# A change to a kernel

A Trainium2 kernel in Tile. Each change is traced through the code before it is run; then its result is given, and at the end why.

## The inputs

From the reference program:

~~~python
D_MODEL = 1024
BATCH = 1
SEQ = 256
DEPTH = 2
CTX_LEN = 256
GRID_W = 64
EPS = 1e-6
F32 = jnp.float32
HY_WIDTH = D_MODEL // 2
HY_ORDER = 2
HY_IN = (HY_ORDER + 1) * HY_WIDTH
HY_SHORT = 3
HY_BANDS = 16
HY_EMB = 2 * HY_BANDS + 1
HY_HIDDEN = 64
HY_DECAY_SLOW = -math.log(1e-2) / 1.5
HY_DECAY_FAST = -math.log(1e-2) / 0.3
HEAD_DIM = 64
N_Q_HEADS = (D_MODEL // 2) // HEAD_DIM
N_KV_HEADS = N_Q_HEADS // 4
Q_PER_KV = N_Q_HEADS // N_KV_HEADS
ATTN_WIDTH = N_Q_HEADS * HEAD_DIM
KV_WIDTH = N_KV_HEADS * HEAD_DIM
IN_EVEN = HY_IN + ATTN_WIDTH + 2 * KV_WIDTH
MIX_EVEN = HY_WIDTH + ATTN_WIDTH
ROPE_THETA = 10000.0
Q_BLOCK = 128
D_FF = 256 * ((8 * D_MODEL // 3 + 255) // 256)
S5_WIDTH = D_MODEL
S5_GROUP = 16
S5_GROUPS = S5_WIDTH // S5_GROUP
S5_STATE = 64
S5_DT_MIN = 1e-3
S5_DT_MAX = 1e-1
N_EXPERTS = 8
TOP_K = 2
D_FF_EXPERT = 7 * D_MODEL // 2
N_EVEN = (DEPTH + 1) // 2
N_ODD = DEPTH // 2
kernel_name = 'hybrid_hyena_gqa_s5_moe_dit'
~~~

The reference program's inputs, by name, type and shape:

~~~text
x: float32 [1, 256, 1024]
c: float32 [1, 1024]
ctx: float32 [1, 256, 1024]
c_ctx: float32 [1024]
ada_w: float32 [2, 1024, 6144]
ada_b: float32 [2, 6144]
norm_mix_pre: float32 [2, 1024]
norm_mix_post: float32 [2, 1024]
norm_ffn_pre: float32 [2, 1024]
norm_ffn_post: float32 [2, 1024]
ev_w_in: float32 [1, 1024, 2304]
ev_hy_conv_w: float32 [1, 3, 1536]
ev_hy_conv_b: float32 [1, 1536]
ev_hy_f_w1: float32 [1, 33, 64]
ev_hy_f_b1: float32 [1, 64]
ev_hy_f_w2: float32 [1, 64, 64]
ev_hy_f_b2: float32 [1, 64]
ev_hy_f_wout: float32 [1, 64, 2048]
ev_hy_freq: float32 [1, 64]
ev_hy_skip: float32 [1, 2, 512]
ev_q_norm: float32 [1, 64]
ev_k_norm: float32 [1, 64]
ev_w_out: float32 [1, 1024, 1024]
ev_ffn_w_gate: float32 [1, 1024, 2816]
ev_ffn_w_up: float32 [1, 1024, 2816]
ev_ffn_w_down: float32 [1, 2816, 1024]
od_w_in: float32 [1, 1024, 1024]
od_s5_lambda_re: float32 [1, 2, 64, 64]
od_s5_lambda_im: float32 [1, 2, 64, 64]
od_s5_log_step: float32 [1, 2, 64]
od_s5_b_re: float32 [1, 2, 64, 64, 16]
od_s5_b_im: float32 [1, 2, 64, 64, 16]
od_s5_c_re: float32 [1, 2, 64, 16, 64]
od_s5_c_im: float32 [1, 2, 64, 16, 64]
od_s5_d: float32 [1, 1024]
od_glu_w_a: float32 [1, 1024, 1024]
od_glu_w_b: float32 [1, 1024, 1024]
od_router: float32 [1, 1024, 8]
od_moe_w_gate: float32 [1, 8, 1024, 3584]
od_moe_w_up: float32 [1, 8, 1024, 3584]
od_moe_w_down: float32 [1, 8, 3584, 1024]
~~~

## The kernel

This version passes the check below. Parts that the changes do not touch are left out, as marked.

~~~python
import math
from contextlib import ExitStack
import numpy as np
import concourse.bass as bass
import concourse.tile as tile
from concourse import mybir
F32 = mybir.dt.float32
F32R = mybir.dt.float32r
BF16 = mybir.dt.bfloat16
I32 = mybir.dt.int32
AF = mybir.ActivationFunctionType
OP = mybir.AluOpType
AX = mybir.AxisListType
PSUM = bass.MemoryType.PSUM
P = 128
D = 1024
KD = D // P
TOK = 512
EPS = 1e-6
FF = 2816
NFT = FF // P
NE = 8
FFE = 3584
def build(tc, A, out, stages=("s0", "mix0", "ffn0", "mix1", "moe"), dbg=None):
    nc = tc.nc
    V, S, G, T, SY = nc.vector, nc.scalar, nc.gpsimd, nc.tensor, nc.sync
    dbg = dbg or {}
    es = ExitStack()
    def open_pool(st, name, bufs=1, space=None, side=None):
        kw = {"reuse_waits": "tile"}
        if space is not None:
            kw["space"] = space
        if side is not None:
            kw["side"] = side
        return st.enter_context(tc.tile_pool(name=name, bufs=bufs, **kw))
# ... lines 36 to 41 left out
    W_ = {"first": []}
    def open_w(st, name, raw, hl):
        W_["p"] = open_pool(st, name, 1, side="right")
        W_["hl"] = hl
        W_["ring"] = [lambda: W_["p"].tile([P, 2048], F32, tag="w", name="w", bufs=raw)] * raw
    open_w(es, "wp", 4, 4)
    apool = open_pool(es, "ada", side="right")
    def bank(name, tag="b", n=None):
        return W_["ps"].tile([P, 512], F32, tag=tag, name=name, bufs=n or W_["n"])
    def fbank(name):
        return psf.tile([P, 512], F32, tag="f", name=name, bufs=1)
    def open_ps(st, name, n):
        W_["ps"] = open_pool(st, name, 1, PSUM)
        W_["n"] = n
    def dump(name, ap):
        if name in dbg:
            SY.dma_start(dbg[name], ap)
    fill = []
    def step(n=1, jobs=fill):
        while n > 0 and jobs:
            try:
                next(jobs[0])
                n -= 1
            except StopIteration:
                jobs.pop(0)
    def drain():
        step(1 << 30)
    cpk = cp.tile([P, 712], F32, name="cpk")
# ... lines 70 to 76 left out
    cnd = hp.tile([32, P], F32, tag="hH", name="cnd")
# ... lines 78 to 84 left out
    rows = hp.tile([P, P], F32, tag="hL", name="rows")
    V.memset(rows, 0.0)
    epsc = cp.tile([P, 1], F32, name="epsc")
    V.memset(epsc, EPS)
    S.activation(cnd[0:16], cnd[0:16], AF.Silu)
    scol = cp.tile([P, KD, 32], F32, name="scol")
# ... lines 91 to 94 left out
    fqc = cp.tile([P, 3], F32, name="fqc")
    V.tensor_copy(fqc, pc[:, 16:19])
    cols = cp.tile([P, P], F32, name="cols")
# ... lines 98 to 101 left out
    def prow(r, n, src, w=P):
        G.dma_start(rows[r:r + n, 0:w], src)
    def param_cols():
        pc = fbank("pc")
        T.transpose(pc[:, 0:P], rows, ident)
        V.tensor_copy(cols, pc[:, 0:P])
    def tok_src(t):
        a = A["ctx"] if t < 2 else A["x"]
        return a[0, (t % 2) * P:(t % 2 + 1) * P, :]
    def raw_tile():
        if W_["first"]:
            return W_["first"].pop(0)()
        W_["ring"].append(W_["ring"].pop(0))
        return W_["ring"][-1]()
    def more_raw(*tiles):
        W_["ring"][:0] = [lambda t=t: t for t in tiles]
    def kload(w2d, k0, c0, n):
        nk = 2048 // n
        w = raw_tile()
        SY.dma_start(w.rearrange("p (k c) -> p k c", k=nk),
                     w2d[k0 * P:(k0 + nk) * P, c0:c0 + n].rearrange("(k p) c -> p k c", p=P))
        return w
    def wsplit(w, n=2048, eng=None):
        hl = []
        for i in range(2):
            h = W_["p"].tile([P, 1024], F32R, tag="wh", name="wh", bufs=W_["hl"])
            l = W_["p"].tile([P, 1024], F32R, tag="wl", name="wl", bufs=W_["hl"])
# ... lines 129 to 133 left out
        def get(o, n):
            h, l = hl[o // 1024]
            o %= 1024
            return h[:, o:o + n], l[:, o:o + n]
        return get
    def mm3(b, aH, aL, bH, bL, start, stop):
        T.matmul(b, aH, bH, start=start, stop=False)
        T.matmul(b, aL, bH, start=False, stop=False)
        T.matmul(b, aH, bL, start=False, stop=stop)
    def sqrt_table(after):
        d = sm.tile([P, 1], F32, tag="sqt", name="sqt")
        S.activation(d, after, AF.Sqrt, scale=0.0, bias=epsc)
    def split_to(h, l, src, eng=None):
        S.activation(h, src, AF.Copy)
        (eng or V).tensor_tensor(l, src, h.bitcast(F32), op=OP.subtract)
    def rsqrt_(ss, n, inv_n, name):
        v = sm.tile([P, n], F32, tag="rv%d" % n, name="rv")
        y = sm.tile([P, n], F32, tag=name, name="ry")
        q = sm.tile([P, n], F32, tag="rq%d" % n, name="rq")
        S.activation(q, ss, AF.Sqrt, scale=inv_n, bias=epsc)
        V.tensor_scalar(v, ss, inv_n, EPS, OP.mult, OP.add)
        V.reciprocal(y, q)
        V.tensor_tensor(q, y, y, op=OP.mult)
        V.scalar_tensor_tensor(q, q, -0.5, v, OP.mult, OP.mult)
        V.scalar_tensor_tensor(y, q, 1.5, y, OP.add, OP.mult)
        return y
    adr = tc.dram_tile([2, 2, 6 * D], F32, name="adr")
    acol = {}
    def ada_pair(layer, p):
        rb = apool.tile([P, 512], F32, tag="adb", name="adb")
        ac = cp.tile([P, 16, 2], F32, tag="ac%d%d" % (layer, p), name="acol")
# ... lines 165 to 168 left out
        if p > 0:
            gb = apool.tile([P, 512], F32, tag="adg", name="adg")
# ... lines 171 to 175 left out
        b = psa.tile([P, 512], F32, tag="a", name="adp", bufs=1)
# ... lines 177 to 196 left out
    def row_load(tp, src, tag):
        r = tp.tile([P, D], F32, tag=tag, name="row")
        S.dma_start(r, src.to_broadcast([P, D]))
        return r
    def gate_rows(layer, chunk, tp, streams=(0, 1)):
        return [row_load(tp, adr[layer, s:s + 1, chunk * D:(chunk + 1) * D], "grow%d" % s) for s in streams]
    def mod_cols(layer, chunk, gain_col):
        def col(c):
            o = (c % 2) * KD
            return acol[layer, c // 2][:, o:o + KD, :]
        Gc = cp.tile([P, KD, 2], F32, tag="mg%d%d" % (layer, chunk), name="mg")
        V.scalar_tensor_tensor(Gc, col(chunk + 1), 1.0, gain_col.unsqueeze(2).to_broadcast([P, KD, 2]),
                               OP.add, OP.mult)
        return Gc, col(chunk)
    def h_tiles(pool):
        return [pool.tile([P, KD, TOK], F32R, tag=t_, name=t_) for t_ in ("hH", "hL")]
    def prenorm(t, x_, xs, mod, h2, tp, perm=False):
        hH, hL = h2
        s = t // 2
        ss = sm.tile([P, 1], F32, tag="pss", name="pss")
        sq = tp.tile([P, D], BF16, tag="sq", name="sq")
# ... lines 218 to 222 left out
        for kh in range(2):
            b = bank("ptr")
            ht = tp.tile([P, 4, P], F32, tag="ht", name="ht", bufs=2)
# ... lines 226 to 247 left out
    def prenorm_all(mod, h2, tp, perm=False):
        for t in range(4):
            x_ = tp.tile([P, D], F32, tag="xs", name="xs", bufs=2)
            S.dma_start(x_, tok_src(t) if cur[0] is None else xd[cur[0]][t])
            for _ in prenorm(t, x_, x_, lambda: mod, h2, tp, perm):
                pass
    def boundary(t, x_, b2, rowg, mod, h2, tp, perm=False, store=None):
        postnorm(x_, b2, rowg, tp)
        if store is not None:
            SY.dma_start(store, x_)
        yield
        xs = tp.tile([P, D], F32, tag="xs", name="xs", bufs=2)
        yield from prenorm(t, x_, xs, lambda: mod, h2, tp, perm)
    def token_major(hH, hL, W, c0, cb_=None):
        bs = [bank("tm") for _ in range(4)]
        for u in range(2):
            get = wsplit(kload(W, 4 * u, c0, 512))
            for t in range(4):
                for kk in range(4):
                    k = 4 * u + kk
                    mm3(bs[t], hH[:, k, t * P:(t + 1) * P], hL[:, k, t * P:(t + 1) * P],
                        *get(kk * 512, 512), k == 0, k == KD - 1)
                if cb_ is not None:
                    cb_()
        return bs
    xd = [tc.dram_tile([4, P, D], F32, name="xd%d" % i) for i in range(3)]
    cur = [None]
    def xload(tp, ts=(0, 1, 2, 3)):
        xr = tp.tile([P, len(ts), D], F32, tag="xr", name="xr")
        for i, t in enumerate(ts):
            S.dma_start(xr[:, i, :], tok_src(t) if cur[0] is None else xd[cur[0]][t])
        return xr
    def xstore(xr, i, ts=(0, 1, 2, 3)):
        for j, t in enumerate(ts):
            SY.dma_start(xd[i][t], xr[:, j, :])
        cur[0] = i
    def postnorm(x_, b2, rowg, tp, ss=None, tmt=None, out_=None):
        if ss is None:
            ss = [None, None]
        tms = []
        for h in range(2):
            if ss[h] is None:
                ss[h] = sumsq(b2[h], tp, "Sel" if out_ else "psq")
        for h in range(2):
            tm = tmt() if tmt else tp.tile([P, 512], F32, tag="ptm", name="ptm", bufs=2)
            V.tensor_tensor(tm, b2[h], rowg[:, h * 512:(h + 1) * 512], op=OP.mult)
            tms.append(tm)
        s1 = sm.tile([P, 1], F32, tag="qs1", name="qs1")
        V.tensor_tensor(s1, ss[0], ss[1], op=OP.add)
        r = rsqrt_(s1, 1, 1.0 / D, "prs")
        for h in range(2):
            cs = slice(h * 512, (h + 1) * 512)
            V.scalar_tensor_tensor(x_[:, cs], tms[h], r, x_[:, cs], OP.mult, OP.add)
            if out_ is not None:
                (SY, S)[h].dma_start(out_[:, cs], x_[:, cs])
    def sumsq(b, tp, tag="psq"):
        ss = sm.tile([P, 1], F32, tag="qss", name="qss", bufs=4)
        sq = tp.tile([P, 512], BF16, tag=tag, name="psq", bufs=1)
        S.activation(sq, b, AF.Square, accum_out=ss)
        return ss
    NG = 64
# ... lines 309 to 312 left out
    TWO_PI = 2.0 * math.pi
    C1 = float(np.float32(6.28125))
    C2 = float(np.float32(TWO_PI - 6.28125))
    PI_LO = float(np.float32(3.1415925))
    MAGIC = 12582912.0
    def reduce_angle(a, n):
        V.tensor_scalar(n, a, 1.0 / TWO_PI, MAGIC, OP.mult, OP.add)
        V.tensor_scalar(n, n, -MAGIC, None, OP.add)
        V.scalar_tensor_tensor(a, n, -C1, a, OP.mult, OP.add)
        V.scalar_tensor_tensor(a, n, -C2, a, OP.mult, OP.add)
        V.tensor_scalar(a, a, PI_LO, -PI_LO, OP.min, OP.max)
    def s5_prep():
        with tc.tile_pool(name="s5c", bufs=1) as pc_, ExitStack() as es5:
            PEt = pc_.tile([P, 3, NG, 8], F32, name="PEt")
            PFt = pc_.tile([P, 3, NG, 8], F32, name="PFt")
            co = pc_.tile([P, 2, NG], F32, name="co")
            Kf = pc_.tile([P, NG, 16], F32, name="Kf")
            Kb = pc_.tile([P, NG, 16], F32, name="Kb")
            with tc.tile_pool(name="s5a", bufs=1) as pa:
                def small(nm):
                    return pa.tile([64, P], F32, tag=nm, name=nm)
# ... lines 334 to 337 left out
                dt = pa.tile([64, 2], F32, name="dt")
# ... lines 339 to 352 left out
                q4 = pa.tile([64, 4, P], F32, name="q4")
# ... lines 354 to 375 left out
                pw = pa.tile([P, 2, NG, 9], F32, name="pw")
# ... lines 377 to 379 left out
                u1 = pa.tile([P, NG, 4], F32, name="u1")
                u2 = pa.tile([P, NG, 4], F32, name="u2")
                def cmul(dst, x_, y_, w):
                    xr_, xi_ = x_
                    yr_, yi_ = y_
                    a_, b_ = u1[:, :, 0:w], u2[:, :, 0:w]
                    V.tensor_tensor(a_, xr_, yr_, op=OP.mult)
                    V.tensor_tensor(b_, xi_, yi_, op=OP.mult)
                    V.tensor_tensor(dst[0], a_, b_, op=OP.subtract)
                    V.tensor_tensor(a_, xr_, yi_, op=OP.mult)
                    V.tensor_tensor(b_, xi_, yr_, op=OP.mult)
                    V.tensor_tensor(dst[1], a_, b_, op=OP.add)
                def pws(lo, hi, bc=None):
                    r = [pw[:, i, :, lo:hi] for i in range(2)]
                    return r if bc is None else [x.to_broadcast([P, NG, bc]) for x in r]
# ... lines 395 to 397 left out
                lv = pa.tile([P, 5, 2, NG, 1], F32, name="lv")
# ... lines 399 to 402 left out
                ax = pa.tile([P, 5, 2, NG, 2], F32, name="ax")
# ... lines 404 to 416 left out
            pb_ = es5.enter_context(tc.tile_pool(name="s5b", bufs=1))
            Cz = pc_.tile([P, 2, 256], F32, name="Cz")
            G.memset(Cz, 0.0)
            for g8 in range(8):
                gs = slice(g8 * 8, g8 * 8 + 8)
                crow = pb_.tile([P, 2, P], F32, tag="crow", name="crow")
                bb = pb_.tile([P, 2, 8, 16], F32, tag="bb", name="bb")
# ... lines 424 to 432 left out
                C4 = pb_.tile([P, 4, 8, 16], F32, tag="C4", name="C4")
# ... lines 434 to 441 left out
                B4 = pb_.tile([P, 4, 8, 16], F32, tag="B4", name="B4")
                w_ = pb_.tile([P, 2, 8, 16], F32, tag="w_", name="w_")
# ... lines 444 to 452 left out
                for gh in range(2):
# ... lines 454 to 456 left out
                    def tab(t, r):
                        return t[:, r, g4, :].unsqueeze(3).to_broadcast(sh4)
                    def vec(x, r):
                        return x[:, r, l4, :].unsqueeze(2).to_broadcast(sh4)
                    ET = pb_.tile([P, 2, 4, 8, 16], F32, tag="ET", name="ET", bufs=2)
                    tm = pb_.tile([P, 4, 8, 16], F32, tag="etm", name="etm")
# ... lines 463 to 468 left out
                    def et(r, g):
                        return ET[:, r, g].rearrange("p j k -> p (j k)")
                    e_ = pb_.tile([P, 4, 256], F32, tag="e_", name="e_")
# ... lines 472 to 477 left out
                    ks = pb_.tile([P, P], F32, tag="ks", name="ks")
                    S.activation(ks, kb[:, 0:P], AF.Copy)
                    for g2 in range(2):
                        b = W_["ps"].tile([P, 512], F32, tag="s5", name="s5e", bufs=2)
# ... lines 482 to 490 left out
                    F_ = pb_.tile([P, 4, 2, 8, 16], F32, tag="F_", name="F_")
                    tm = pb_.tile([P, 4, 8, 16], F32, tag="etm", name="etm")
# ... lines 493 to 500 left out
            with tc.tile_pool(name="s5d", bufs=1) as pd:
                tm = pd.tile([P, NG, 16], F32, name="dtm")
                kz_ = pd.tile([P, NG, 16], F32, name="kz0")
# ... lines 504 to 514 left out
    def hid(ft):
        i = ft // 8
        if i not in hids:
            hids[i] = hp.tile([P, 8, TOK], F32, tag=("hH", "hL")[i], name="hid")
        return hids[i][:, ft % 8, :]
    Fg, Fu, Fd = A["ev_ffn_w_gate"][0], A["ev_ffn_w_up"][0], A["ev_ffn_w_down"][0]
    def ffn_act(b, sg, act, f, tp):
        if act:
            sg = tp.tile([P, 512], F32, tag="sg", name="sg", bufs=2)
            S.activation(sg, b, AF.Silu)
            return sg
        V.tensor_tensor(hid(f), b, sg, op=OP.mult)
    def ffn_first(h2, tp, tag):
        hH, hL = h2
# ... lines 529 to 541 left out
    if "mix0" in stages:
        es0, es1, esB = ExitStack(), ExitStack(), ExitStack()
        open_ps(esB, "psB", 6)
        if True:
            mk = open_pool(es0, "mk")
            dH = mk.tile([P, 2048], F32R, name="dftH")
            dL = mk.tile([P, 2048], F32R, name="dftL")
            fwd = [d[:, 0:1024].rearrange("p (k f) -> p k f", k=2) for d in (dH, dL)]
            inv = [d[:, 1024:2048].rearrange("p (k t) -> p k t", k=4) for d in (dH, dL)]
            KA = mk.tile([P, 2, 1024], F32, name="KA")
            KZ = mk.tile([P, 2, 1024], F32, name="KZ")
            KB = mk.tile([P, 1024], F32, name="KB")
# ... lines 554 to 556 left out
            zT = fp.tile([33, 256], F32, name="zT")
            SY.dma_start(zT, A["k_z"])
            w1 = fp.tile([33, 2, 64], F32, name="w1")
            S.dma_start(w1[:, 0, :], A["ev_hy_f_w1"][0])
            V.tensor_copy(w1[:, 1, :], w1[:, 0, :])
            w2 = fp.tile([64, 2, 64], F32, name="w2")
# ... lines 563 to 569 left out
            dec = fp.tile([P, 2, 2, 512], F32, name="dec")
            G.dma_start(dec, A["k_dec"].rearrange("p (t w c) -> p t w c", t=2, w=2))
            xs0 = pn.tile([P, 4, D], F32, name="xs0")
# ... lines 573 to 583 left out
            fb = fp.tile([P, 2], F32, name="fb")
            V.tensor_tensor(fb, fqc[:, 1:3], fq.to_broadcast([P, 2]), op=OP.mult)
            def sin_layer(pre, j):
                a = fp.tile([P, 256], F32, tag="sa", name="sa")
                n = fp.tile([P, 256], F32, tag="sn", name="sn")
                h = fp.tile([P, 256], F32, tag="sh%d" % j, name="sh")
                V.tensor_scalar(a, pre, fq, fb[:, j:j + 1], OP.mult, OP.add)
                reduce_angle(a, n)
                S.activation(h, a, AF.Sin)
                return h
# ... lines 594 to 600 left out
            h2s = fp.tile([P, 256], F32R, name="h2s")
            S.activation(h2s, h2, AF.Copy)
            V.tensor_tensor(h2s[64:128], h2[64:128], h2s[64:128].bitcast(F32), op=OP.subtract)
            sg = fp.tile([P, 2, 1024], F32, name="sg")
            df = fp.tile([P, 2, 1024], F32, name="df")
            for t in range(2):
                for o in range(2):
                    bs = [bank("f3") for _ in range(2)]
                    us = []
                    for h in range(2):
                        for i, w in enumerate(wo(h * 1024 + o * 512, 512)):
                            T.matmul(bs[h], h2s[:, t * P:(t + 1) * P], w, start=(i == 0), stop=(i == 1))
                        u = fp.tile([P, 512], F32, tag="u%d" % h, name="u")
# ... lines 614 to 666 left out
            dump("hH", hH.bitcast(F32))
            dump("hL", hL.bitcast(F32))
            esF.close()
            mp = open_pool(es0, "m0")
# ... lines 671 to 674 left out
            vtok = mp.tile([P, 4, 512], F32, name="vtok")
            z1tok = mp.tile([P, 4, 512], F32, name="z1tok")
            z2T = mp.tile([P, 4, TOK], F32, name="z2T")
            vt = mp.tile([P, 4, 128], F32, name="vt")
            qT = mp.tile([P, 4, TOK], F32, name="qT")
            kz = mp.tile([P, 2, TOK], F32, name="kz")
            G.memset(kz, 0.0)
            gq = mp.tile([P, 2, 64], F32, name="gq")
            G.dma_start(gq[:, 0, :], A["ev_q_norm"].to_broadcast([P, 64]))
            G.dma_start(gq[:, 1, :], A["ev_k_norm"].to_broadcast([P, 64]))
            def qk_norm(q3, n, g):
                sq = pj.tile([P, 512], F32, tag="sqh", name="sqh", bufs=1)
                ssq = sm.tile([P, n], F32, tag="ssq%d" % n, name="ssq")
                sq3 = sq[:, 0:n * 64].rearrange("p (h d) -> p h d", h=n)
                S.activation(sq3, q3, AF.Square)
                V.tensor_reduce(ssq, sq3, axis=AX.X, op=OP.add)
                r = rsqrt_(ssq, n, 1.0 / 64, "rqk")
                V.tensor_tensor(q3, q3, r.unsqueeze(2).to_broadcast([P, n, 64]), op=OP.mult)
                V.tensor_tensor(q3, q3, g.unsqueeze(1).to_broadcast([P, n, 64]), op=OP.mult)
            def do_rope(q3, n, t):
# ... lines 695 to 697 left out
                a1 = pj.tile([P, 8, 32], F32, tag="ra1", name="ra1", bufs=1)[:, 0:n]
                a2 = pj.tile([P, 8, 32], F32, tag="ra2", name="ra2", bufs=1)[:, 0:n]
                a3 = pj.tile([P, 8, 32], F32, tag="ra3", name="ra3", bufs=1)[:, 0:n]
# ... lines 701 to 707 left out
            def k_post(t, k_):
                k3 = k_.rearrange("p (h d) -> p h d", h=2)
                qk_norm(k3, 2, gq[:, 1, :])
                if t >= 2:
                    do_rope(k3, 2, t)
                def tr():
                    b = bank("kT")
                    T.transpose(b[:, 0:P], k_, ident)
                    V.tensor_copy(kz[0:64, 0, t * P:(t + 1) * P], b[0:64, 0:P])
                    V.tensor_copy(kz[64:128, 1, t * P:(t + 1) * P], b[64:128, 0:P])
                late.append(tr)
            def q_post(t, q_):
                q3 = q_.rearrange("p (h d) -> p h d", h=8)
                qk_norm(q3, 8, gq[:, 0, :])
                if t >= 2:
                    do_rope(q3, 8, t)
                def tr():
                    b = bank("qT")
                    for a in range(4):
                        T.transpose(b[:, a * P:(a + 1) * P], q_[:, a * P:(a + 1) * P], ident)
                    S.activation(qT[:, :, t * P:(t + 1) * P], b.rearrange("p (a q) -> p a q", a=4), AF.Copy)
                late.append(tr)
            get = wsplit(kload(Win, 0, 2048, 256))
            for t in range(4):
                b = bank("kv")
                for k in range(KD):
                    mm3(b[:, 0:256], hH[:, k, t * P:(t + 1) * P], hL[:, k, t * P:(t + 1) * P],
                        *get(k * 256, 256), k == 0, k == KD - 1)
                k_ = pj.tile([P, 128], F32, tag="k_", name="k_", bufs=4)
                S.activation(k_, b[:, 0:128], AF.Copy)
                S.activation(vt[:, t, :], b[:, 128:256], AF.Copy)
                post.append((k_post, t, k_))
            qb = token_major(hH, hL, Win, 1536, step)
            for t in range(4):
                q_ = pj.tile([P, 512], F32, tag="q_", name="q_", bufs=4)
# ... lines 743 to 745 left out
            def z_tr(z, dst, ct):
                def tr():
                    tt = bank("hyt")
                    for t in range(4):
                        T.transpose(tt[:, t * P:(t + 1) * P], z[:, t * P:(t + 1) * P], ident)
                    S.activation(dst[:, :, ct * P:(ct + 1) * P],
                                 tt.rearrange("p (t c) -> p t c", t=4), AF.Copy)
                return tr
            for c in range(3):
                for ct in range(4):
# ... lines 756 to 758 left out
                    for k in range(KD):
                        mm3(b, *get(k * 256 + (ct % 2) * P, P), hH[:, k, :], hL[:, k, :], k == 0, k == KD - 1)
                    for f in late:
                        f()
# ... lines 763 to 765 left out
                    z = z2T[:, ct, :] if c == 2 else pj.tile([P, TOK], F32, tag="zc", name="zc", bufs=2)
# ... lines 767 to 788 left out
            yH = hp.tile([P, KD, TOK], F32R, tag="hH", name="yH")
            yL = hp.tile([P, KD, TOK], F32R, tag="hL", name="yL")
            def conv_spec(src, o):
                Y = lt.tile([P, 4, 512], F32, tag="Y", name="Y")
                cs = slice(o * 512, (o + 1) * 512)
                get = wsplit(src.rearrange("p t c -> p (t c)"), 1024)
                for f in range(2):
# ... lines 796 to 801 left out
                    t2 = lt.tile([P, 512], F32, tag="st2", name="st2")
# ... lines 803 to 805 left out
                    t4 = lt.tile([P, 512], F32, tag="st4", name="st4")
# ... lines 807 to 810 left out
            def hyena0(s):
                Y = conv_spec(vtok[:, 2 * s:2 * s + 2, :], 0)
                for t in range(2):
                    b = bank("c0", "cv", 2)
                    for k in range(4):
                        ts = slice(t * P, (t + 1) * P)
                        mm3(b, inv[0][:, k, ts], inv[1][:, k, ts], *Y(k * 512, 512), k == 0, k == 3)
                    zt = z1tok[:, 2 * s + t, :]
                    V.tensor_tensor(zt, b, zt, op=OP.mult)
            def hyena1(s):
                Y = conv_spec(z1tok[:, 2 * s:2 * s + 2, :], 1)
                for c in range(4):
                    b = bank("c1", "cv", 2)
                    for k in range(4):
                        mm3(b[:, 0:256], *Y(k * 512 + c * P, P), inv[0][:, k, :], inv[1][:, k, :], k == 0, k == 3)
                    y = lt.tile([P, 256], F32, tag="yh", name="yh", bufs=2)
                    V.tensor_tensor(y, b[:, 0:256], z2T[:, c, s * 256:(s + 1) * 256], op=OP.mult)
                    split_to(yH[:, c, s * 256:(s + 1) * 256], yL[:, c, s * 256:(s + 1) * 256], y)
            def attn(s, h):
# ... lines 830 to 832 left out
                PT = lt.tile([P, 4, 256], F32, tag="PT", name="PT", bufs=2)
                for t2 in range(2):
# ... lines 835 to 837 left out
                    mx = sm.tile([P, 4], F32, tag="mx", name="mx", bufs=4)
                    V.tensor_reduce(mx[:, 0:1], b[:, 0:n], axis=AX.X, op=OP.max)
                    V.tensor_scalar(mx[:, 1:2], mx[:, 0:1], -0.125, None, OP.mult)
                    p = lt.tile([P, 512], F32, tag="p", name="p", bufs=2)
# ... lines 842 to 868 left out
            for i, (s_, h) in enumerate(heads):
                if i in convs:
                    convs[i][0](convs[i][1])
                PT = attn(s_, h)
# ... lines 873 to 881 left out
        esD = ExitStack()
        hq = open_pool(esQ, "hq", side="right")
        op_ = open_pool(esD, "wo")
        open_ps(esD, "psD", 2)
        xr = xload(op_)
        gm = gate_rows(0, 2, op_)
        modf = mod_cols(0, 3, gffn0)
        Wo = A["ev_w_out"][0]
        h2 = hH, hL = h_tiles(hq)
        for p in range(2):
            ys = {}
            for h in range(2):
# ... lines 894 to 902 left out
                for t in range(2):
                    ys[t, h] = op_.tile([P, 512], F32, tag="ys%d%d" % (t, h), name="ys")
                    S.activation(ys[t, h], bs[t], AF.Copy)
            for t in range(2):
                tt = 2 * p + t
                fill.append(boundary(tt, xr[:, tt, :], [ys[t, 0], ys[t, 1]], gm[p], modf, h2, op_,
                                     store=xd[0][tt]))
            if p == 0:
                step(2)
        cur[0] = 0
        ffn_first(h2, op_, "o")
        dump("xm", xr)
        esD.close()
    if "ffn0" in stages:
# ... lines 917 to 919 left out
        hids[2] = fp.tile([P, NFT - 16, TOK], F32, name="hid")
        if "mix0" not in stages:
# ... lines 922 to 926 left out
            tp = open_pool(es1, "ffn")
            hq = open_pool(esQ, "hq", side="right")
            h2 = hH, hL = h_tiles(hq)
            prenorm_all(mod_cols(0, 3, gffn0), h2, tp)
            es1.close()
# ... lines 932 to 938 left out
        for f2 in range(1, NFT // 2):
            sgs = []
            for W in (Fg, Fu):
                get = wsplit(kload(W, 0, f2 * 256, 256))
                for f in range(2):
                    b = bank("gu")
                    for k in range(KD):
                        mm3(b, *get(k * 256 + f * P, P), hH[:, k, :], hL[:, k, :], k == 0, k == KD - 1)
                    if W is Fg:
                        sgs.append(ffn_act(b, None, True, None, gu))
# ... lines 949 to 961 left out
        modm = mod_cols(1, 0, gmix[1])
        h2 = hH, hL = h_tiles(hq)
        for p in range(2):
            xr = xload(dp, (2 * p, 2 * p + 1))
            bs = [[bank("dn", "dn", 4) for _ in range(2)] for t in range(2)]
            for f2 in range(NFT // 2):
                get = wsplit(kload(Fd, 2 * f2, 0, 1024))
                dd = []
                for f in range(2):
                    dH = dp.tile([P, 256], F32R, tag="dH", name="dH", bufs=4)
                    dL = dp.tile([P, 256], F32R, tag="dL", name="dL", bufs=4)
# ... lines 973 to 982 left out
            if p == 0:
                ys = [[dp.tile([P, 512], F32, tag="ys%d%d" % (t, h), name="ys") for h in range(2)] for t in range(2)]
# ... lines 985 to 999 left out
    def route_setup(mp, tp, hf):
        rt = tp.tile([P, KD, NE], F32, name="rt")
# ... lines 1002 to 1004 left out
        gn = tp.tile([P, D], F32, tag="xT", name="gn", bufs=2)
        S.dma_start(gn, A["norm_ffn_pre"][1:2].to_broadcast([P, D]))
        Gr, shr = mod_cols(1, 3, gffn1)
        Rm = tp.tile([P, KD, 32], F32, name="Rm")
        G.memset(Rm, 0.0)
        V.tensor_tensor(Rm[:, :, 0:NE], rt, Gr[:, :, 1:2].to_broadcast([P, KD, NE]), op=OP.mult)
        shB = tp.tile([P, KD, P], F32, tag="xT", name="shB", bufs=2)
# ... lines 1012 to 1015 left out
        crow = tp.tile([P, NE], F32, name="crow")
        V.tensor_copy(crow, b[:, 0:NE])
        V.scalar_tensor_tensor(sc, sc, 1.0, gn, OP.add, OP.mult)
        hfS = hp.tile([P, 2, 2, D], F32R, tag="hH", name="hfS")
        R_.update(tp=tp, hf=hf, sh=sh, sc=sc, Rm=Rm, crow=crow, hfH=hfS[:, 0], hfL=hfS[:, 1])
        for nm in ("lg", "rk", "sel", "gate", "posm"):
            R_[nm] = mp.tile([P, 2, NE], F32, name=nm)
        R_["cnt"] = mp.tile([P, NE], F32, name="cnt")
    def route_tile(t, x_):
        tp, lg, rk, sel, posm = [R_[n] for n in ("tp", "lg", "rk", "sel", "posm")]
        xT = tp.tile([P, KD, P], F32, tag="xT", name="xT", bufs=2)
# ... lines 1027 to 1031 left out
        ss = sm.tile([P, 1], F32, tag="pss", name="pss")
        sq = tp.tile([P, D], BF16, tag="sq", name="sq")
# ... lines 1034 to 1040 left out
        pt = tp.tile([P, P], F32, tag="lgp", name="lgp", bufs=2)
# ... lines 1042 to 1045 left out
        c1 = tp.tile([P, NE, NE], F32, tag="c1", name="c1", bufs=2)
        c2 = tp.tile([P, NE, NE], F32, tag="c2", name="c2", bufs=2)
# ... lines 1048 to 1062 left out
    def route_rows(t, x_):
        hf, r = R_["hf"][:, t, :], rr[t]
        for h in range(2):
            cs = slice(h * 512, (h + 1) * 512)
            V.scalar_tensor_tensor(hf[:, cs], x_[:, cs], r, R_["sc"][:, cs], OP.mult, OP.mult)
            V.tensor_tensor(hf[:, cs], hf[:, cs], R_["sh"][:, cs], op=OP.add)
            split_to(R_["hfH"][:, t, cs], R_["hfL"][:, t, cs], hf[:, cs], G)
    def route_slots(tp, e2):
        Sel = tp.tile([P, 2, 2, P], F32R, tag="Sel", name="Sel", bufs=1)
        for t in range(2):
            for e in range(2):
                V.tensor_scalar(Sel[:, t, e, :], iota, R_["posm"][:, t, e2 * 2 + e:e2 * 2 + e + 1], None, OP.is_equal)
        return Sel
    def route_gates(tp):
        lg, rk, sel = R_["lg"], R_["rk"], R_["sel"]
        m = [tp.tile([P, 2, NE], F32, name="m%d" % i) for i in range(2)]
        v = [tp.tile([P, 2, 1], F32, name="v%d" % i) for i in range(2)]
        tq = tp.tile([P, 2, NE], F32, name="tq")
# ... lines 1081 to 1096 left out
    def route_scatter(tp, Sel):
        SelT = tp.tile([P, 2, 256], F32R, tag="SelT", name="SelT", bufs=1)
        b = bank("selT", "x")
        for e in range(2):
            for t in range(2):
                o = e * 256 + t * P
                T.transpose(b[:, o:o + P], Sel[:, t, e, :].bitcast(F32), ident)
        S.activation(SelT, b.rearrange("p (e t) -> p e t", e=2), AF.Copy)
        return SelT
    def hd_tile():
        hds[0] ^= 1
        return apool.tile([P, 512], F32, tag=("adb", "adg")[hds[0]], name="hd")
    def moe_space():
        x1 = hp.tile([P, 2, 2048], F32, tag="hL", name="x1w")
        mw = moep.tile([P, 2, 2048], F32, name="mw")
        more_raw(x1[:, 0], x1[:, 1], mw[:, 0], mw[:, 1])
    def moe_first(sp):
        r = W_["ring"]
        z = hq.tile([P, 2, 2048], F32, tag="hH", name="zw")
        once = [moep.tile([P, 2048], F32, tag=tag, name="yw") for tag in ("y", "acc")]
        W_["first"] = r + [lambda t=t: t for t in (*once, sp[:, 0], z[:, 0], z[:, 1], sp[:, 1])]
        r += [lambda: z[:, 0], lambda: z[:, 1]]
        for u in range(2):
            first[0, u] = wsplit(kload(A["od_moe_w_gate"][0, 0], 4 * u, 0, 512), eng=G)
    first, hds = {}, [0]
    esZ, es3, es6 = ExitStack(), ExitStack(), ExitStack()
    if "mix1" in stages:
        if "ffn0" not in stages:
# ... lines 1125 to 1129 left out
            tp = open_pool(es6, "pn1")
            hq = open_pool(esQ, "hq", side="right")
            h2 = hH, hL = h_tiles(hq)
            prenorm_all(mod_cols(1, 0, gmix[1]), h2, tp, True)
            es6.close()
            fill2 = [ada_pair(1, 1), ada_pair(1, 2)]
        open_ps(es6, "psM", 6)
        mp = open_pool(es3, "m1")
        ax = mp.tile([P, 5, 2, NG, 2], F32, name="axl")
        S.dma_start(ax.rearrange("p l w g r -> p l w (g r)"), dA)
        U = []
        for h in range(2):
            U.append(mp.tile([P, 32 * 64 + 64], F32, tag="U%d" % h, name="U"))
            G.memset(U[h][:, 32 * 64:], 0.0)
        XS, St = {}, {}
        HG = NG // 2
        def evac(dst, src, act):
            if act:
                S.activation(dst, src, AF.Copy)
            else:
                V.tensor_copy(dst, src)
        def s5_in(h, cb_=None):
            utm = mp.tile([P, HG, 4, 16], F32, tag="utm", name="utm")
            bs = token_major(hH, hL, A["od_w_in"][0], h * 512, cb_)
            for jp in range(4):
                evac(utm[:, :, jp, :], bs[jp].rearrange("p (g k) -> p g k", g=HG), jp % 2 or h)
# ... lines 1156 to 1188 left out
        def s5_scan(h):
# ... lines 1190 to 1192 left out
            for l in range(5):
# ... lines 1194 to 1197 left out
                t1 = mp.tile([P, 16, HG, 2], F32, tag="ct1", name="ct1")[:, 0:n]
                t2 = mp.tile([P, 16, HG, 2], F32, tag="ct2", name="ct2")[:, 0:n]
# ... lines 1200 to 1208 left out
            for t_ in range(32):
# ... lines 1210 to 1213 left out
                t1 = mp.tile([P, HG, 2], F32, tag="st1", name="st1", bufs=2)
                t2 = mp.tile([P, HG, 2], F32, tag="st2", name="st2", bufs=2)
# ... lines 1216 to 1218 left out
                s_ = mp.tile([P, HG, 2], F32, tag="st3", name="st3", bufs=3)
# ... lines 1220 to 1235 left out
        def s5_readout(h, yb_):
            for u in range(4):
                w = raw_tile()
                SY.dma_start(w.rearrange("p (j s c) -> p j s c", j=4, s=2),
                             dF[:, h * HG:(h + 1) * HG].rearrange("p (j s) c -> p j s c", j=4)[:, :, 2 * u:2 * u + 2])
                for s2 in range(2):
                    gs = (2 * u + s2) % 4
                    for r in range(2):
                        for j in range(4):
                            o = (j * 2 + s2) * 256 + r * P
                            T.matmul(yb_[u // 2][32 * j:32 * j + 32, gs * P:(gs + 1) * P],
                                     St[h][:, :, j * 8 + 2 * u + s2, r], w[:, o:o + P], start=False, stop=(gs == 3 and r == 1))
        def s5_out(h, yb_):
            yt = mp.tile([P, 8, P], F32, tag="yt", name="yt")
            z = mp.tile([P, 4, 256], F32, tag="z", name="z")
# ... lines 1251 to 1262 left out
        GLU = ("od_glu_w_b", "od_glu_w_a")
        glb = {}
        def glu_part(h, ab, u, cb_=None, ts=(0, 1), get=None):
            if u == 0 and 0 in ts:
                glb[h, ab] = [bank("gl", "gl", 4) for _ in range(2)]
            if get is None:
                get = wsplit(kload(A[GLU[ab]][0], 4 * u, h * 512, 512))
            for t in ts:
                for kk in range(4):
                    k = 4 * u + kk
                    mm3(glb[h, ab][t], zS[:, 0, k, t * P:(t + 1) * P], zS[:, 1, k, t * P:(t + 1) * P],
                        *get(kk * 512, 512), k == 0, k == KD - 1)
                if cb_ is not None:
                    cb_()
        XS[0] = hp.tile([P, 2, 32, HG, 2], F32, tag="hH", name="X0")
        s5_in(0)
        s5_chunks(0)
        St[0] = mp.tile([P, 32, HG, 2], F32, tag="St0", name="St0")
        fill.append(s5_scan(0))
        s5_in(1, lambda: step(3))
        XS[1] = hp.tile([P, 2, 32, HG, 2], F32, tag="hL", name="X1")
        zS = hq.tile([P, 2, KD, 256], F32R, tag="hH", name="zS")
# ... lines 1285 to 1290 left out
        St[1] = mp.tile([P, 32, HG, 2], F32, tag="St1", name="St1")
# ... lines 1292 to 1315 left out
        sp = hq.tile([P, 2, 2048], F32, tag="hL", name="sp")
# ... lines 1317 to 1320 left out
        def glu_act(h, ab, t):
            o = ov[t][:, h, :]
            if ab == 0:
                S.activation(o, glb[h, 0][t], AF.Sigmoid)
            else:
                V.tensor_tensor(o, o, glb[h, 1][t], op=OP.mult)
                ssv[t][h] = sumsq(o, gp_)
        for h, ab in ((0, 0), (0, 1), (1, 0)):
# ... lines 1329 to 1331 left out
            for t in range(2):
                glu_act(h, ab, t)
        sqrt_table(ov[1][:, 1, 0:1])
        gets = [wsplit(kload(A[GLU[1]][0], 4 * u, 512, 512)) for u in range(2)]
        for t in range(2):
# ... lines 1337 to 1346 left out
    def overflow_expert(ei, op_, mp, m2, dP, hfH, hfL, acc, Wg, Wu, Wd, NC):
        pg = op_.tile([P, 4], F32, name="pg")
        SY.dma_start(pg, dP[bass.ds(ei, 1)].rearrange("o p c -> p (o c)"))
        s2 = m2.tile([P, 512], F32R, tag="mdH", name="s2")
        for t in range(2):
            V.tensor_scalar(s2[:, t * P:(t + 1) * P], iota, pg[:, t:t + 1], None, OP.is_equal)
        b = bank("os", "x")
        for t in range(2):
            T.transpose(b[:, t * P:(t + 1) * P], s2[:, t * P:(t + 1) * P].bitcast(F32), ident)
        s2T = m2.tile([P, 512], F32, tag="SelT", name="s2T", bufs=1)
        V.tensor_copy(s2T[:, 0:256], b[:, 0:256])
        xg = m2.tile([P, KD, 256], F32, tag="xgL", name="xg2", bufs=1)
        for k in range(KD):
            b = bank("og", "x")
            for i, (src, t) in enumerate(((hfH, 0), (hfH, 1), (hfL, 0), (hfL, 1))):
                T.matmul(b[:, 0:P], src[:, t, k * P:(k + 1) * P], s2[:, t * P:(t + 1) * P],
                         start=(i == 0), stop=(i == 3))
            V.tensor_copy(xg[:, k, 0:P], b[:, 0:P])
        def wdyn(W, k0, c0, n):
            nk = 2048 // n
            w = raw_tile()
            SY.dma_start(w.rearrange("p (k c) -> p k c", k=nk),
                         W[bass.ds(ei, 1), k0 * P:(k0 + nk) * P, c0:c0 + n].rearrange("o (k p) c -> p (o k) c", p=P))
            return w
        yb = [bank("oy", "yb") for _ in range(2)]
        for c in range(NC):
            bs = []
            for W in (Wg, Wu):
                b = bank("ogu", "gu")
                for u in range(2):
                    w = wdyn(W, 4 * u, c * 512, 512)
                    for kk in range(4):
                        k = 4 * u + kk
                        T.matmul(b, xg[:, k, 0:P], w[:, kk * 512:(kk + 1) * 512], start=(k == 0), stop=(k == KD - 1))
                bs.append(b)
            hd = hd_tile()
            S.activation(hd, bs[0], AF.Silu)
            V.tensor_tensor(hd, bs[1], hd, op=OP.mult)
            b = bank("oht", "mt", 1)
            for f in range(4):
                T.transpose(b[:, f * P:(f + 1) * P], hd[:, f * P:(f + 1) * P], ident)
            hT = m2.tile([P, 512], F32, tag="mdL", name="ohT")
            V.tensor_copy(hT, b)
            for u in range(2):
                w = wdyn(Wd, c * 4 + 2 * u, 0, 1024)
                for f2 in range(2):
                    f = 2 * u + f2
                    for h in range(2):
                        cs = slice(f2 * 1024 + h * 512, f2 * 1024 + (h + 1) * 512)
                        T.matmul(yb[h], hT[:, f * P:(f + 1) * P], w[:, cs], start=(c == 0 and f == 0),
                                 stop=(c == NC - 1 and f == 3))
        y = mp.tile([P, D], F32, tag="y", name="oy")
        for h in range(2):
            V.tensor_copy(y[:, h * 512:(h + 1) * 512], yb[h])
        for t in range(2):
            for h in range(2):
                b = bank("osc", "x")
                cs = slice(h * 512, (h + 1) * 512)
                T.matmul(b, s2T[:, t * P:(t + 1) * P], y[:, cs], start=True, stop=True)
                V.scalar_tensor_tensor(acc[:, t, cs], b, pg[:, 2 + t:3 + t], acc[:, t, cs], OP.mult, OP.add)
    if "moe" in stages:
        es4 = ExitStack()
        if "mix1" not in stages:
# ... lines 1410 to 1413 left out
            xr = xload(moep, (2, 3))
            hq = open_pool(esQ, "hq", side="right")
            moe_space()
            sp = hq.tile([P, 2, 2048], F32, tag="hL", name="sp")
# ... lines 1418 to 1421 left out
            for t in range(2):
                route_tile(t, xr[:, t, :])
                route_rows(t, xr[:, t, :])
        Wg, Wu, Wd = A["od_moe_w_gate"][0], A["od_moe_w_up"][0], A["od_moe_w_down"][0]
        CAP = P
        mp = moep
        hfH, hfL, gate, posm, cnt = [R_[n] for n in ("hfH", "hfL", "gate", "posm", "cnt")]
        es3.close()
        es6.close()
        esA.close()
        open_ps(es4, "psX", 2)
        if True:
            m2 = open_pool(es4, "moe2", 2)
            def gather(e2):
                if e2 % 2:
                    xB = hq.tile([P, 2, KD, 256], F32R, tag="hL", name="xB")
                    xH, xL = xB[:, 0], xB[:, 1]
                else:
                    xH = m2.tile([P, KD, 256], F32R, tag="xgH", name="xgH", bufs=1)
                    xL = m2.tile([P, KD, 256], F32R, tag="xgL", name="xgL", bufs=1)
                Sel = route_slots(m2, e2)
                for k2 in range(KD // 2):
                    for src, dst, act in ((hfH, xH, True), (hfL, xL, False)):
                        b = bank("xg", "x")
                        for k in range(2):
                            kc = (k2 * 2 + k) * P
                            for t in range(2):
                                T.matmul(b[:, k * 256:(k + 1) * 256], src[:, t, kc:kc + P],
                                         Sel[:, t].rearrange("p e s -> p (e s)"),
                                         start=(t == 0), stop=(t == 1))
                        o = dst[:, k2 * 2:k2 * 2 + 2, :]
# ... lines 1453 to 1455 left out
                        else:
                            V.tensor_copy(o, i_)
                sels[e2] = Sel
                return xH, xL
            NC, pend_hd = FFE // 512, [None]
            def up_chunk(e, c, xH, xL, so):
                bs = []
                for i, W in enumerate((Wg, Wu)):
                    b = bank("mgu", "gu")
                    for u in range(2):
                        get = first.pop((i, u), None) or wsplit(kload(W[e], 4 * u, c * 512, 512))
                        for kk in range(4):
                            k = 4 * u + kk
                            mm3(b, xH[:, k, so:so + P], xL[:, k, so:so + P], *get(kk * 512, 512),
                                k == 0, k == KD - 1)
                    bs.append(b)
                hd = hd_tile()
                S.activation(hd, bs[0], AF.Silu)
                pend_hd[0] = hd
                V.tensor_tensor(hd, bs[1], hd, op=OP.mult)
                b = bank("mht", "mt", 1)
                for f in range(4):
                    T.transpose(b[:, f * P:(f + 1) * P], hd[:, f * P:(f + 1) * P], ident)
                dH = m2.tile([P, 512], F32R, tag="mdH", name="mdH")
                dL = m2.tile([P, 512], F32R, tag="mdL", name="mdL")
                split_to(dH, dL, b)
                return dH, dL
            def down_chunk(e, c, dH, dL, yb):
                for u in range(2):
                    get = wsplit(kload(Wd[e], c * 4 + 2 * u, 0, 1024))
                    for f2 in range(2):
                        f = 2 * u + f2
                        fs = slice(f * P, (f + 1) * P)
                        for h in range(2):
                            mm3(yb[h], dH[:, fs], dL[:, fs], *get(f2 * 1024 + h * 512, 512),
                                c == 0 and f == 0, c == NC - 1 and f == 3)
            def scatter(acc, e, yH, yL):
                for t in range(2):
                    for h in range(2):
                        b = bank("sct", "x")
                        cs = slice(h * 512, (h + 1) * 512)
                        T.matmul(b, SelT[e // 2][:, e % 2, t * P:(t + 1) * P], yH[:, cs], start=True, stop=False)
                        T.matmul(b, SelT[e // 2][:, e % 2, t * P:(t + 1) * P], yL[:, cs], start=False, stop=True)
                        V.scalar_tensor_tensor(acc[:, t, cs], b, gate[:, t, e:e + 1], acc[:, t, cs],
                                               OP.mult, OP.add)
            def finish(e, yb):
                y = mp.tile([P, 2, D], F32R, tag="y", name="ym")
                yH, yL = y[:, 0], y[:, 1]
                for h in range(2):
                    cs = slice(h * 512, (h + 1) * 512)
                    split_to(yH[:, cs], yL[:, cs], yb[h])
                return e, yH, yL
            xs_, sels, SelT = {}, {}, {}
            xs_[0] = gather(0)
            dump("lg", R_["lg"])
            route_gates(mp)
            dump("gate", gate)
            pend, done, ybs = None, None, {}
            for i in range(NE * NC + 1):
                e, c = divmod(i, NC)
                if i < NE * NC:
                    if c == 0:
                        ybs[e] = [bank("yb", "yb") for _ in range(2)]
                    d = up_chunk(e, c, *xs_[e // 2], (e % 2) * P)
                else:
                    d = None
                if done is not None:
                    scatter(acc, *done)
                    done = None
                if pend is not None:
                    pe_, pc__, pd_ = pend
                    down_chunk(pe_, pc__, pd_[0], pd_[1], ybs[pe_])
                    if pc__ == NC - 1:
                        done = finish(pe_, ybs.pop(pe_))
                pend = (e, c, d)
                if i == 2:
                    acc = mp.tile([P, 2, D], F32, tag="acc", name="acc")
                    G.memset(acc, 0.0)
                if c == 2 and e % 2 == 0 and e < NE:
                    SelT[e // 2] = route_scatter(m2, sels[e // 2])
                if c == 4 and e % 2 == 1 and e < NE - 1:
                    xs_[e // 2 + 1] = gather(e // 2 + 1)
                if i == NE * NC - 1:
                    gfr = m2.tile([P, D], F32, tag="xgH", name="gfr", bufs=1)
                    S.dma_start(gfr, adr[1, 1:2, 5 * D:6 * D].to_broadcast([P, D]))
            sqrt_table(pend_hd[0][:, 0:1])
            scatter(acc, *done)
            if CAP < 2 * P:
                mxc = mp.tile([1, 1], F32, name="mxc")
                mxi = mp.tile([1, 1], I32, name="mxi")
                V.tensor_reduce(mxc, cnt[0:1, :], axis=AX.X, op=OP.max)
                V.tensor_copy(mxi, mxc)
                rv = nc.values_load(mxi[0:1, 0:1], min_val=0, max_val=2 * P)
                dP = tc.dram_tile([NE, P, 4], F32, name="dP")
                with tc.tile_pool(name="ovf", bufs=1) as op_:
                    with tc.If(rv > CAP):
                        pk = op_.tile([P, NE, 4], F32, name="pk")
                        V.tensor_scalar(pk[:, :, 0:2], posm.rearrange("p t e -> p e t"), float(-CAP), None, OP.add)
                        V.tensor_copy(pk[:, :, 2:4], gate.rearrange("p t e -> p e t"))
                        SY.dma_start(dP.rearrange("e p c -> p e c"), pk)
                        with tc.For_i(0, NE, 1) as ei:
                            overflow_expert(ei, op_, mp, m2, dP, hfH, hfL, acc, Wg, Wu, Wd, NC)
            for t in range(2):
                postnorm(xr[:, t, :], [acc[:, t, 0:512], acc[:, t, 512:1024]], gfr, m2, None, hd_tile,
                         out[0, t * P:(t + 1) * P, :])
        es4.close()
# ... lines 1562 to 1565 left out
def consts():
    L = 256
# ... lines 1568 to 1575 left out
    col = np.tile(np.arange(64, dtype=f32), 4)
# ... lines 1577 to 1610 left out
_INS = ['x', 'c', 'ctx', 'c_ctx', 'ada_w', 'ada_b', 'norm_mix_pre', 'norm_mix_post', 'norm_ffn_pre',
# ... lines 1612 to 1616 left out
_OUTS = [((1, 256, 1024), 'float32')]
def kernel(**inputs):
# ... lines 1619 to 1624 left out
    for name, a in src.items():
        a = np.ascontiguousarray(a)
        arrays[f"in_{name}_dram"] = a
        args[name] = nc.dram_tensor(f"in_{name}_dram", a.shape, mybir.dt.from_np(a.dtype), kind="ExternalInput").ap()
    outs = []
    for i, (shape, dtype) in enumerate(_OUTS):
        dt = mybir.dt.from_np(np.dtype(dtype))
        outs.append(nc.dram_tensor(f"out_{i}_dram", shape, dt, kind="ExternalOutput").ap())
# ... lines 1633 to 1638 left out
~~~

## The check

Each version is built for the chip and then run in the instruction-level simulator with its race detector on. The run must end, and the outputs must be finite and agree with the reference within bounds. A version can fail by a data race, a semaphore race, a deadlock, NaN or inf, wrong values, a read of memory that it has not written, or a refusal by the build. The simulator fills memory that was never written with NaN and refuses most reads of bytes that still belong to an earlier tile. Tile gives a tile its slot at its first write; tiles of one tag take their slots in the order in which the code first writes them, while other ready work may be reordered; a deadlock over slots is found when the kernel is built. The race detector takes semaphore waits and drains, with what follows from them, as order. Queue order serves between TensorE's matmuls and transposes, except in the row-tile case below; on another engine it does not order a compute instruction's write after an earlier compute instruction's read, whatever the distance. It also counts as data races, when nothing orders them, two engines on one PSUM bank and 32-partition quadrant, reads included; two matmuls from different row tiles of one tiling mode into one bank and quadrant; and two Pool instructions in which different Q7 cores both read or both write the same 16 partitions, the cores being counted from each operand's start partition. A wait on an engine's compute instruction covers its earlier compute instructions. Most reads of SBUF or PSUM bytes last written under another tensor's name are refused, padding included.

## Change 1, to the kernel above

~~~diff
--- before.py
+++ after.py
@@ -1457,7 +1457,7 @@
                             V.tensor_copy(o, i_)
                 sels[e2] = Sel
                 return xH, xL
-            NC, pend_hd = FFE // 512, [None]
+            NC = FFE // 512
             def up_chunk(e, c, xH, xL, so):
                 bs = []
                 for i, W in enumerate((Wg, Wu)):
@@ -1471,7 +1471,6 @@
                     bs.append(b)
                 hd = hd_tile()
                 S.activation(hd, bs[0], AF.Silu)
-                pend_hd[0] = hd
                 V.tensor_tensor(hd, bs[1], hd, op=OP.mult)
                 b = bank("mht", "mt", 1)
                 for f in range(4):
@@ -1538,8 +1537,6 @@
                 if i == NE * NC - 1:
                     gfr = m2.tile([P, D], F32, tag="xgH", name="gfr", bufs=1)
                     S.dma_start(gfr, adr[1, 1:2, 5 * D:6 * D].to_broadcast([P, D]))
-            sqrt_table(pend_hd[0][:, 0:1])
-            scatter(acc, *done)
             if CAP < 2 * P:
                 mxc = mp.tile([1, 1], F32, name="mxc")
                 mxi = mp.tile([1, 1], I32, name="mxi")
@@ -1555,6 +1552,8 @@
                         SY.dma_start(dP.rearrange("e p c -> p e c"), pk)
                         with tc.For_i(0, NE, 1) as ei:
                             overflow_expert(ei, op_, mp, m2, dP, hfH, hfL, acc, Wg, Wu, Wd, NC)
+            sqrt_table(epsc)
+            scatter(acc, *done)
             for t in range(2):
                 postnorm(xr[:, t, :], [acc[:, t, 0:512], acc[:, t, 512:1024]], gfr, m2, None, hd_tile,
                          out[0, t * P:(t + 1) * P, :])
~~~

### Trace

1. Hunks in order.
- `NC, pend_hd = FFE // 512, [None]` becomes `NC = FFE // 512`, which is 7.
- `pend_hd[0] = hd` goes from `up_chunk`.
- `sqrt_table(pend_hd[0][:, 0:1])` and `scatter(acc, *done)` leave the place before `if CAP < 2 * P:`.
- `sqrt_table(epsc)` and `scatter(acc, *done)` enter after the `tc.If`/`tc.For_i` block and before `postnorm`. The buffers include `done`'s `ym` (pool `mp`, tag "y"), `SelT[3]` (pool `m2`, tag "SelT"), `acc`, and banks of tag "x".

2. Does any use of `pend_hd` remain? Its only printed uses were the list, the assignment and the `sqrt_table` call, and all three are gone. `NC` is still defined. No name error arises.

3. Is `sqrt_table(epsc)` legal? It issues `S.activation(d, after, AF.Sqrt, scale=0.0, bias=epsc)` with `epsc` as input and bias. `epsc` is [P, 1] F32 in SBUF, written by `V.memset(epsc, EPS)`. The output `d` is [P, 1] and the function yields sqrt(EPS), which is finite. Losing the dependence on `hd` affects only when the table is loaded. Closed.

4. What does `done` hold after the loop? The loop runs i = 0..56. At i = 55, e = 7 and c = 6, and `up_chunk` makes the last chunk. At i = 56, `d = None`, `pend` is (7, 6, d), `down_chunk` runs, and since `pc__ == NC - 1`, `done = finish(7, ...)`. So `done` = (7, yH, yL), with both views in the `ym` tile, and its scatter is the moved one.

5. What does the moved scatter read? With e = 7 its matmuls use `SelT[e // 2]` = `SelT[3]` as the stationary operand. That tile was made at e = 6, c = 2 by `SelT[e // 2] = route_scatter(m2, sels[e // 2])`, from `tp.tile([P, 2, 256], F32R, tag="SelT", name="SelT", bufs=1)`. Its last readers are now the matmuls after the conditional block.

6. Does the block between claim that slot? CAP = 128 < 256, so the block is always traced, whatever `rv` is at run time. `overflow_expert` receives the same `m2` and creates `s2T = m2.tile([P, 512], F32, tag="SelT", name="s2T", bufs=1)`. Its first write is `V.tensor_copy(s2T[:, 0:256], b[:, 0:256])`. The tag has one slot, which `SelT[3]` holds until its last reader. Before the change that reader preceded the block. Now it follows it.

7. Might the scheduler hoist scatter's matmuls above the If, since they read only `SelT[3]` and `ym`? They write `b = bank("sct", "x")`. Within the block `bank("os", "x")`, `bank("og", "x")` and `bank("osc", "x")` use the same PSUM tag of pool psX, whose count is 2. Tiles of one tag are first written in code order, so the "sct" banks come only after all those banks. An If is also scheduled as one discrete unit, so scatter cannot slip inside between them. The hoist is closed off.

8. This gives the cycle. The `s2T` write waits for the slot of `SelT[3]`; that slot waits for scatter's matmuls; they wait for "x" banks whose turn comes after the block; the block contains the `s2T` write.

9. Is there a second such place? `y = mp.tile([P, D], F32, tag="y", name="oy")` in the block shares tag "y" of `mp = moep` with `ym`, which the late scatter still reads. The bufs of moep stands in unprinted lines, so this one may add a second cycle. The step 8 cycle does not need it.

10. Would `acc` be wrong otherwise? Both the overflow path and scatter add into `acc`, and `V.scalar_tensor_tensor(acc..., OP.mult, OP.add)` commutes up to rounding. `postnorm` follows both. `gfr` is tag "xgH", which the block does not touch. No fault there.

11. Weighing: the `SelT` slot cycle exists on every schedule and does not depend on whether any expert overflows, because allocation happens over the traced code. It is met at the build, before any value or race could be. The forecast is a slot deadlock, with `s2T` waiting on `SelT[3]`.

Verdict before the run: it deadlocks (chance of passing: 4 in 100).

### Result

The version deadlocked.

~~~text
DeadlockException: Deadlock detected!
Tile s2T_17658 (needed by I-17633, BassTileConditionalBlock from kernel.py::1548) is waiting for a slot of tag 'SelT' of pool 'moe2' (bufs=1); all of that tag's slots are held by SelT_15964.
If the tiles on a line above must be live at the same time, raise bufs= for their tag or give some of them another tag.
  line 1632, in kernel: with tile.TileContext(nc) as tc:
~~~

## Trying a fix

Step 6 names it: `s2T_17658` wants the one `SelT` slot of `moe2`, held by `SelT_15964` until the moved `scatter`. Step 9's `oy` likely repeats it on tag "y". Both need slots free before the block: `mdH` has two, and `xgL` frees after `xg2`'s last matmul.

~~~diff
--- before.py
+++ after.py
@@ -1354,5 +1354,5 @@
         for t in range(2):
             T.transpose(b[:, t * P:(t + 1) * P], s2[:, t * P:(t + 1) * P].bitcast(F32), ident)
-        s2T = m2.tile([P, 512], F32, tag="SelT", name="s2T", bufs=1)
+        s2T = m2.tile([P, 512], F32, tag="mdH", name="s2T")
         V.tensor_copy(s2T[:, 0:256], b[:, 0:256])
         xg = m2.tile([P, KD, 256], F32, tag="xgL", name="xg2", bufs=1)
@@ -1396,5 +1396,5 @@
                         T.matmul(yb[h], hT[:, f * P:(f + 1) * P], w[:, cs], start=(c == 0 and f == 0),
                                  stop=(c == NC - 1 and f == 3))
-        y = mp.tile([P, D], F32, tag="y", name="oy")
+        y = m2.tile([P, D], F32, tag="xgL", name="oy", bufs=1)
         for h in range(2):
             V.tensor_copy(y[:, h * 512:(h + 1) * 512], yb[h])
~~~

`s2` and `s2T` fill the two `mdH` slots, whose earlier tiles are last read by `down_chunk` before the block. `oy` needs 4 KiB of the 8 KiB `xgL` slot and is written after every matmul that reads `xg2`. No slot grows, and `SelT[3]` and `ym` stay untouched until the late scatter. The remaining risk is a slot passing from `xg2` to `oy` inside the loop, as `hd_tile` already does, or another tile in left-out lines; both seem small. Chance of passing: 86 in 100.

The patched version passed the check.

The run confirms that the version builds and passes with `s2T` on "mdH" and `oy` on "xgL"; it was not run on a chip. The patch cures the fault and keeps the late scatter; the printed lines show no part of the change given up. The `oy` hunk was not tested alone and rests on a guess about `moep`'s count. For `oy`, `xg2` leaves "xgL" inside the block.

## Why change 1 failed

By the check's description, tiles of one tag are first written in code order, and a deadlock over slots is found when the kernel is built. The `tc.If` block is scheduled as one unit, so a slot whose last reader stands outside the block and cannot be issued before it cannot serve a tile first written inside it. Here the late scatter's matmuls cannot go ahead, because they write banks of tag "x" that come after the block's own. Before the change, the last scatter stood ahead of the block, so its reads of `SelT[3]` and `ym` ended there and released both slots.

On a chip. The build stops while the instructions are being ordered, so no program exists and nothing reaches a chip.

The trace in hindsight. The step that decided it is step 6, which finds `s2T` on the single "SelT" slot. Step 7 supplies why the reader cannot be hoisted, and step 8 closes the loop. The message confirms the tile, the tag, `bufs=1` and the holder; it does not confirm the "x" bank link in step 7, which rests on the order rule and the printed tags.

Step 9 rested on left-out lines for the `moep` slot count. The message names only "SelT", and no run tested whether tag "y" would deadlock alone; the patched version no longer has that sharing, because `oy` sits in `m2` under tag "xgL".

To carry over. When a reader is moved past a `tc.If` block, check every tag its input tiles hold against tiles first written inside the block, even on a branch that may not execute; check also the PSUM tag the reader writes, since it can prevent the reader from going ahead.
